# A change to a kernel

A Trainium2 kernel in Tile. Each change is traced through the code before it is run; then its result is given, and at the end why.

## The inputs

From the reference program:

~~~python
D_MODEL = 1024
BATCH = 1
SEQ = 256
DEPTH = 2
N_GROUPS = 4
GROUP_WIDTH = D_MODEL // N_GROUPS
MIX_WIDTH = N_GROUPS * GROUP_WIDTH
HEAD_DIM = 64
GROUP_HEADS = GROUP_WIDTH // HEAD_DIM
N_IN_SLICES = 10
ROPE_THETA = 10000.0
MOBA_BLOCK = 256
MOBA_TOPK = 3
MOBA_QCHUNK = 16
DILATED_CONFIGS = ((128, 1), (512, 4), (2048, 16))
GMLP_CHUNK = 128
GMLP_GROUPS = 4
CONV_WIDTH = 31
D_FF_DENSE = 2816
N_EXPERTS = 8
TOP_K = 2
D_FF_EXPERT = 3584
MOE_ROW_BLOCK = 256
N_DENSE_LAYERS = (DEPTH + 1) // 2
N_MOE_LAYERS = DEPTH // 2
NORM_EPS = 1e-6
NEG_INF = -1e30
ATTN_SCALE = HEAD_DIM ** -0.5
kernel_name = 'hybrid_moba_dilated_gmlp_conformer_moe_block'
~~~

The reference program's inputs, by name, type and shape:

~~~text
x: float32 [1, 256, 1024]
c: float32 [1, 1024]
positions: int32 [1, 256]
ada_w: float32 [2, 1024, 6144]
ada_b: float32 [2, 6144]
mix_pre_g: float32 [2, 1024]
mix_post_g: float32 [2, 1024]
ffn_pre_g: float32 [2, 1024]
ffn_post_g: float32 [2, 1024]
w_in: float32 [2, 1024, 2560]
w_out: float32 [2, 1024, 1024]
group_out_g: float32 [2, 4, 256]
gmlp_ws: float32 [2, 4, 128, 128]
gmlp_b: float32 [2, 4, 128]
conv_w: float32 [2, 31, 256]
conv_b: float32 [2, 256]
conv_ln_g: float32 [2, 256]
conv_ln_b: float32 [2, 256]
ffn_w_gate: float32 [1, 1024, 2816]
ffn_w_up: float32 [1, 1024, 2816]
ffn_w_down: float32 [1, 2816, 1024]
router_w: float32 [1, 1024, 8]
router_b: float32 [1, 8]
moe_w_gate: float32 [1, 8, 1024, 3584]
moe_w_up: float32 [1, 8, 1024, 3584]
moe_w_down: float32 [1, 8, 3584, 1024]
~~~

## The kernel

This version passes the check below. Parts that the changes do not touch are left out, as marked.

~~~python
import math
from contextlib import ExitStack, contextmanager
from functools import partial
import numpy as _np
import concourse.bass as bass
import concourse.tile as tile
from concourse import mybir
from concourse._compat import with_exitstack
F = mybir.dt.float32
FR = mybir.dt.float32r
I32 = mybir.dt.int32
AF = mybir.ActivationFunctionType
OP = mybir.AluOpType
P = 128
D = 1024
S = 256
KC = D // P
NL = 2
EPS = 1e-6
HD = 64
NE = 8
FF = 2816
FE = 3584
CW = 31
UN = 2048
HU = UN // 2
RAW = 3
RAW2 = 7
HL = 6
NPOOL = 12
RAW1 = 1
F1 = 2
XC = 0
R1 = 4
CH = True
LATE = 2
OVER = 2
AHEAD = 2
MAN = {mybir.EngineType.Pool}
ALL = {mybir.EngineType.Pool, mybir.EngineType.PE, mybir.EngineType.DVE, mybir.EngineType.Activation}
BIG = 3.0e38
ADA_V = tuple((1, s) for s in (0, 1, 3, 4))
VEC = {}
# ... lines 44 to 50 left out
NV = _o
# ... lines 52 to 60 left out
ROWS = {}
# ... lines 62 to 65 left out
NROW = _o
def fr(ap):
    return ap.bitcast(FR)
@with_exitstack
def kernel_body(ctx: ExitStack, tc: tile.TileContext, a: dict):
    nc = tc.nc
    V, A, G, T, SY = nc.vector, nc.scalar, nc.gpsimd, nc.tensor, nc.sync
    const = ctx.enter_context(tc.tile_pool(name="const", bufs=1))
    rawp = ctx.enter_context(tc.tile_pool(name="rawp", bufs=RAW))
    hip = ctx.enter_context(tc.tile_pool(name="hip", bufs=HL))
    lop = ctx.enter_context(tc.tile_pool(name="lop", bufs=HL))
    small = ctx.enter_context(tc.tile_pool(name="small", bufs=3))
    mmp = ctx.enter_context(tc.tile_pool(name="mmp", bufs=4, space=bass.MemoryType.PSUM))
    trp = ctx.enter_context(tc.tile_pool(name="trp", bufs=2, space=bass.MemoryType.PSUM))
    accp = ctx.enter_context(tc.tile_pool(name="accp", bufs=2, space=bass.MemoryType.PSUM))
    gatep = ctx.enter_context(tc.tile_pool(name="gatep", bufs=1))
    sqp = ctx.enter_context(tc.tile_pool(name="sqp", bufs=1))
    hTp = ctx.enter_context(tc.tile_pool(name="hTp", bufs=1))
    early = ExitStack()
    pre = early.enter_context(tc.tile_pool(name="pre", bufs=1))
    rawp1 = early.enter_context(tc.tile_pool(name="rawp1", bufs=RAW1))
    con = const.tile([P, NCON], F, name="con")
    con2 = pre.tile([P, NCON2], F, name="con2")
    vec = pre.tile([P, NV], F, name="vec")
    rows = pre.tile([P, NROW], F, name="rows")
    rbias = const.tile([P, NE], F, name="rbias")
    posi = const.tile([P, 2], I32, name="posi")
    x = const.tile([P, 2, D], F, name="x")
    gw = pre.tile([P, NL, 4, P], F, name="gw")
    half_ = const.tile([P, 4], F, name="half")
    G.memset(half_, -0.5)
    def cn(n):
        o, w = CON[n] if n in CON else CON2[n]
        return (con if n in CON else con2)[:, o:o + w]
    def vc(n, i, w=KC):
        o = VEC[n][0] + i
        return vec[:, o:o + w]
    ident, ones = cn("ident"), cn("ones")
    def mm_t(name):
        return mmp.tile([P, 512], F, name=name, tag="mm")
    def tr_t(name):
        return trp.tile([P, 4, P], F, name=name, tag="tr")
    def acc_t(name):
        return accp.tile([P, 512], F, name=name, tag="acc")
    def raw_tile(pool):
        return pool.tile([P, UN], F, name="raw", tag="raw")
    ring = {"n": 0, "slots": [rawp] * RAW + [rawp1] * RAW1, "ready": []}
    def load(src):
        if ring["ready"]:
            return ring["ready"].pop(0)
        t = raw_tile(ring["slots"][ring["n"] % len(ring["slots"])])
        ring["n"] += 1
        SY.dma_start(t, src)
        return t
    spill = {}
    def part(raw, i, later=None):
        if spill:
            hi, lo = spill["parts"][i]
        else:
            hi = hip.tile([P, HU], F, name="hi", tag="hi")
            lo = lop.tile([P, HU], F, name="lo", tag="lo")
        A.copy(fr(hi), raw[:, i * HU:(i + 1) * HU])
        def low():
            V.tensor_sub(fr(lo), raw[:, i * HU:(i + 1) * HU], hi)
        low() if later is None else later.append(low)
        return hi, lo
    def split(src):
        raw = load(src)
        return [part(raw, i) for i in range(2)]
    region = ExitStack()
    def order(engines):
        region.close()
        region.enter_context(tc.manual_schedule(engines=engines))
    done = []
    @contextmanager
    def behind():
        with ExitStack() as s:
            for ins in done:
                s.enter_context(tc.issue_after(ins.ins))
            yield
    units = []
    ahead = {"half": 0, "raw": None, "parts": {}, "taken": 0}
    def half(later=None):
        u, i = divmod(ahead["half"], 2)
        if u < len(units):
            if i == 0:
                ahead["raw"] = load(units[u])
            ahead["parts"].setdefault(u, []).append(part(ahead["raw"], i, later))
            ahead["half"] += 1
    def take():
        u = ahead["taken"]
        ahead["taken"] += 1
        return ahead["parts"].pop(u)
    def mms(todo):
        for ps, xh, xl, w, off, n, first, last in todo:
            hi, o = w[off // HU][0], off % HU
            T.matmul(ps, fr(xh), fr(hi[:, o:o + n]), start=first, stop=False)
            T.matmul(ps, fr(xl), fr(hi[:, o:o + n]), start=False, stop=False)
        for ps, xh, xl, w, off, n, first, last in todo:
            lo, o = w[off // HU][1], off % HU
            T.matmul(ps, fr(xh), fr(lo[:, o:o + n]), start=False, stop=last)
    def rsqrt(dst, ms, k, mul, add):
        t = small.tile([P, k], F, name="nt", tag="nt")
        if isinstance(mul, float):
            ins = V.tensor_scalar(t, ms, mul, add, op0=OP.mult, op1=OP.add)
        else:
            ins = V.scalar_tensor_tensor(t, ms, add, mul, op0=OP.add, op1=OP.add)
        G.tensor_tensor(dst, t, half_[:, :k], op=OP.pow)
        return ins
    def meansq(dst, src, n, of):
        junk = sqp.tile([P, n], F, name="junk", tag="junk")
        return A.activation(junk, src, AF.Square, scale=of ** -0.5, accum_out=dst)
    sil = pre.tile([P, KC], F, name="sil")
    sil32 = pre.tile([P, KC, 32], F, name="sil32")
    sc = pre.tile([P, 2, 2, 32], F, name="sc")
    mod = const.tile([P, NL, 6, KC], F, name="mod")
    def silu_c():
        V.tensor_scalar(sil, vc("c", 0), 0.5, None, op0=OP.mult)
        th = small.tile([P, KC], F, name="cth", bufs=1)
        A.activation(th, sil, AF.Tanh)
        V.scalar_tensor_tensor(sil, th, 1.0, sil, op0=OP.add, op1=OP.mult)
        V.tensor_copy(sil32, sil[:, :, None].to_broadcast([P, KC, 32]))
    def angles():
        with tc.tile_pool(name="ang", bufs=1) as angp:
            posf = angp.tile([P, 2], F, name="posf")
            V.tensor_copy(posf, posi)
            ang = angp.tile([P, 2, 32], F, name="ang")
            for b in range(2):
                V.tensor_scalar(ang[:, b, :], vc("freq", 0, 32), posf[:, b:b + 1], None, op0=OP.mult)
            MAGIC = 12582912.0
# ... lines 196 to 198 left out
            for i, ph in enumerate((0.25, 0.0)):
                k = angp.tile([P, 2, 32], F, name=f"k{i}")
# ... lines 201 to 203 left out
                r = angp.tile([P, 2, 32], F, name=f"r{i}")
# ... lines 205 to 211 left out
    def ada_done(l, s):
        m = mod[:, l, s, :]
        V.tensor_add(m, m, vc("ada_b", (l * 6 + s) * KC))
        if s in (1, 4):
            V.scalar_tensor_tensor(m, m, 1.0, vc("mix_pre" if s == 1 else "ffn_pre", l * KC),
                                   op0=OP.add, op1=OP.mult)
        elif s in (2, 5):
            V.tensor_mul(m, m, vc("mix_post" if s == 2 else "ffn_post", l * KC))
    def ada_v(l, ss):
        for s in ss:
            for u in range(4):
                raw = load(a["ada_w"][l, s, u])
                for j in range(2):
                    k = 2 * u + j
                    junk = spare["pool"].tile([P, D], F, name="ajunk", tag="ajunk", bufs=1)
                    V.tensor_tensor_reduce(junk, raw[:, j * D:(j + 1) * D], spare["sil"], 1.0, 0.0, OP.mult, OP.add,
                                           accum_out=mod[:, l, s, k:k + 1])
                if u == 3:
                    ada_done(l, s)
                yield
    def ada_t(l, s, bank, raws=None):
        ps = bank("aps")
# ... lines 234 to 241 left out
        acc = sqp.tile([P, D], F, name="arow", tag="k4", bufs=2)
# ... lines 243 to 252 left out
    def in_rows(g, cols):
        for n in range(2):
            ps = tr_t("gps")
            for k in range(4):
                dg = small.tile([P, P], F, name="diag", tag="diag")
                V.tensor_scalar(dg, ident, cols[:, 4 * n + k:4 * n + k + 1], None, op0=OP.mult)
                T.matmul(ps[:, k, :], ones, dg, start=True, stop=True)
            A.copy(g[:, n * 512:(n + 1) * 512], ps.rearrange("p a b -> p (a b)"))
    def gate_rows(l, s):
        g = gatep.tile([P, D], F, name="gate", tag="gate")
        in_rows(g, mod[:, l, s, :])
        return g
    def prenorm(l, f):
        hT = [hTp.tile([P, KC, S], F, name=f"hT{i}", tag=f"hT{i}") for i in range(2)]
        xn = {}
        def scale(b):
            st = small.tile([P, 4], F, name="pst", tag="pst")
            for n in range(2):
                sq = meansq(st[:, n:n + 1], x[:, b, n * 512:(n + 1) * 512], 512, D)
            rsqrt(st[:, 2:3], st[:, 0:1], 1, st[:, 1:2], EPS)
            xn[b] = sqp.tile([P, D], F, name="xn", tag="k4", bufs=2)
            for g in range(2):
                sl = slice(g * 512, (g + 1) * 512)
                ins = V.tensor_scalar(xn[b][:, sl], x[:, b, sl], st[:, 2:3], None, op0=OP.mult)
            return ins, sq
        def turn(b):
            hf = sqp.tile([P, KC, P], F, name="hfl", tag="k4", bufs=2)
# ... lines 280 to 295 left out
    def firstnorm(l, f, pool):
        hT, scale, _ = prenorm(l, f)
        xT = pool.tile([P, KC, S], F, name="xT0")
        def before():
            for b in range(2):
                st = small.tile([P, 4], F, name="pst", tag="pst")
                for n in range(2):
                    meansq(st[:, n:n + 1], x[:, b, n * 512:(n + 1) * 512], 512, D)
                rsqrt(st[:, 2:3], st[:, 0:1], 1, st[:, 1:2], EPS)
                xn = sqp.tile([P, D], F, name="xn", tag="k4", bufs=2)
                for g in range(2):
                    sl = slice(g * 512, (g + 1) * 512)
                    V.tensor_scalar(xn[:, sl], x[:, b, sl], st[:, 2:3], None, op0=OP.mult)
                for g in range(2):
                    ps = tr_t("xps")
                    for k in range(4):
                        T.transpose(ps[:, k, :], xn[:, (4 * g + k) * P:(4 * g + k + 1) * P], ident)
                    V.tensor_copy(xT[:, 4 * g:4 * g + 4, b * P:(b + 1) * P], ps)
        def after():
            for g in range(4):
                fl = sqp.tile([P, 2, S], F, name="fl", tag="k4", bufs=2)
# ... lines 317 to 327 left out
    def postnorm(b, y, g, out=None, beside=lambda: None):
        st = small.tile([P, 4], F, name="qst", tag="qst")
        tt = sqp.tile([P, D], F, name="pnt", tag="k4", bufs=2)
# ... lines 331 to 336 left out
        for n in range(2):
            sl = slice(n * 512, (n + 1) * 512)
            V.scalar_tensor_tensor(x[:, b, sl], tt[:, sl], st[:, 2:3], x[:, b, sl], op0=OP.mult, op1=OP.add)
            if out is not None:
                SY.dma_start(out[:, sl], x[:, b, sl])
    def finish(scale, turn, fill, last, y, g):
        last(0)
        postnorm(0, y(0), g())
# ... lines 345 to 349 left out
        for fn in fill[:F1]:
# ... lines 351 to 355 left out
        turn(1)
        def rest():
            for fn in fill[F1:]:
                fn()
        return rest
    def mixer(l, hT, pending, close, spare):
        with ExitStack() as s:
            mp = s.enter_context(tc.tile_pool(name=f"mx{l}", bufs=1))
            m2 = s.enter_context(tc.tile_pool(name=f"mx2{l}", bufs=2))
            mix = mp.tile([P, 2, D], F, name="mix")
            qk = mp.tile([P, 2, 4, S], F, name="qk", tag="qk")
            qkT = [qk[:, i] for i in range(2)]
            vs = mp.tile([P, 2, 512], F, name="vs")
            xp = mp.tile([P, 2, CW - 1 + S], F, name="xp")
# ... lines 370 to 372 left out
            def proj(n, b, u, w):
                if u == 0:
                    ps[n, b] = mm_t("proj")
                for j in (0, 2):
                    mms([(ps[n, b], hT[0][:, 4 * u + jj, b * P:(b + 1) * P], hT[1][:, 4 * u + jj, b * P:(b + 1) * P], w,
                          jj * 512, 512, u + jj == 0, 4 * u + jj == KC - 1) for jj in (j, j + 1)])
            def rope_a(i, b):
                t1 = m2.tile([P, 8, 2, 32], F, name="t1", tag="w5", bufs=3)
                t2 = m2.tile([P, 8, 2, 32], F, name="t2", tag="w5", bufs=3)
                for f, t in enumerate((t1, t2)):
                    V.tensor_tensor(t.rearrange("p h j i -> p (h j) i"),
                                    ps[1 + i, b].rearrange("p (g i) -> p g i", g=16),
                                    sc[:, f, b, None, :].to_broadcast([P, 16, 32]), op=OP.mult)
                r = m2.tile([P, 8, 2, 32], F, name="roped", tag="w5", bufs=3)
                for j in range(2):
                    V.tensor_tensor(r[:, :, j, :], t1[:, :, j, :], t2[:, :, 1 - j, :], op=OP.add if j else OP.subtract)
                at["rope", i, b] = r
            def rope_b(i, b):
                tp = tr_t("qkp")
                rf = at["rope", i, b].rearrange("p h j i -> p (h j i)")
                for k in range(4):
                    T.transpose(tp[:, k, :], rf[:, k * P:(k + 1) * P], ident)
                A.copy(qkT[i][:, :, b * P:(b + 1) * P], tp)
            def cin_a(b):
                tg = m2.tile([P, S], F, name="tg", tag="w2", bufs=4)
                A.activation(tg, ps[0, b][:, S:], AF.Tanh, scale=0.5)
                at["gl", b] = m2.tile([P, S], F, name="gl", tag="w2", bufs=4)
                V.scalar_tensor_tensor(at["gl", b], tg, 1.0, ps[0, b][:, :S], op0=OP.add, op1=OP.mult)
            def cin_b(b):
                tp = tr_t("glp")
                for h in range(2):
                    T.transpose(tp[:, h, :], at["gl", b][:, h * P:(h + 1) * P], ident)
                A.activation(xp[:, :, CW - 1 + b * P:CW - 1 + (b + 1) * P], tp[:, :2, :], AF.Copy, scale=0.5)
            cy = [mp.tile([P, S], F, name=f"cy{h}") for h in range(2)]
            def taps():
                cg = [mp.tile([P, S], F, name=f"cg{h}") for h in range(2)]
                for t in range(CW):
                    for h in range(2):
# ... lines 411 to 414 left out
                        if t == 0:
                            V.tensor_scalar(cy[h], src, w, vc("conv_b", l * 2 + h, 1), op0=OP.mult, op1=OP.add)
                            for tg in range(CW - NPOOL, CW):
# ... lines 418 to 420 left out
                                else:
                                    p = m2.tile([P, S], F, name="cp", tag="cp")
# ... lines 423 to 430 left out
            def cout_a(b):
                if b == 0:
                    at["cst"] = mp.tile([P, 2, 6], F, name="cst")
                    at["cmv"] = mp.tile([P, 2, 2], F, name="cmv")
                    at["crs"] = mp.tile([P, 2], F, name="crs")
# ... lines 436 to 442 left out
                z = m2.tile([P, S], F, name="cz", tag="w2", bufs=4)
# ... lines 444 to 447 left out
                tz = m2.tile([P, S], F, name="tz", tag="w2", bufs=4)
                A.activation(tz, z, AF.Tanh)
                V.scalar_tensor_tensor(mix[:, b, 3 * S:], tz, 1.0, z, op0=OP.add, op1=OP.mult)
            def vcopy(b):
                A.copy(vs[:, b, :], ps[4, b])
            def score(i, b, hs):
                nk = (b + 1) * P
                mask = cn("maskB" if i else "maskA")[:, S - nk:]
                if hs[0] == 0:
                    at["nm", i, b] = small.tile([P, 4], F, name="nm", tag="nm")
                    at["den", i, b] = small.tile([P, 8], F, name="den", tag="den", bufs=4)
                    at["pr", i, b] = mp.tile([P, 4, nk], F, name="pr", tag=f"pr{b}")
                nm, den, pr = at["nm", i, b], at["den", i, b], at["pr", i, b]
                for h in hs:
# ... lines 462 to 465 left out
                    s_ = m2.tile([P, S], F, name="s_", tag="w2", bufs=4)
# ... lines 467 to 470 left out
            def probs(i, b):
                pr = at["pr", i, b]
                pt = at["pt", i, b] = m2.tile([P, 4 * (b + 1), P], F, name="pt", tag=f"pt{b}")
                for g in range(b + 1):
                    tp = tr_t("ptp")
                    for j in range(4):
                        h, kb = divmod(4 * g + j, b + 1)
                        T.transpose(tp[:, j, :], pr[:, h, kb * P:(kb + 1) * P], ident)
                    A.copy(pt[:, 4 * g:4 * g + 4, :], tp)
            def values(i, b):
                pt, den = at["pt", i, b], at["den", i, b]
                o = acc_t("o")
                for h in range(4):
                    for kb in range(b + 1):
                        T.matmul(o[:, h * HD:(h + 1) * HD], pt[:, h * (b + 1) + kb, :],
                                 vs[:, kb, i * S + h * HD:i * S + (h + 1) * HD], start=kb == 0, stop=kb == b)
                V.reciprocal(den[:, 4:], den[:, :4])
                V.tensor_mul(mix[:, b, i * S:(i + 1) * S].rearrange("p (h d) -> p h d", h=4),
                             o[:, :S].rearrange("p (h d) -> p h d", h=4),
                             den[:, 4:, None].to_broadcast([P, 4, HD]))
            def gmlp_a(b):
                if b == 0:
                    at["gst"] = mp.tile([P, 2, 6], F, name="gst")
                    at["gmv"] = mp.tile([P, 2, 2], F, name="gmv")
                    at["grs"] = mp.tile([P, 2], F, name="grs")
                    at["gel"] = mp.tile([P, 2, 512], F, name="gel")
                st, mv, rs, gel = at["gst"], at["gmv"], at["grs"], at["gel"]
                p = ps[3, b]
                sq = m2.tile([P, 512], F, name="gsq", tag="w5", bufs=3)
# ... lines 500 to 506 left out
            def gmlp_b(b):
                mv, rs, gel = at["gmv"], at["grs"], at["gel"]
                vn = m2.tile([P, S], F, name="vn", tag="w2", bufs=4)
# ... lines 510 to 514 left out
                zb = m2.tile([P, S], F, name="zb", tag="w2", bufs=4)
# ... lines 516 to 518 left out
                V.scalar_tensor_tensor(mix[:, b, 2 * S:3 * S], zb, 0.5, gel[:, b, :S], op0=OP.mult, op1=OP.mult)
            mT = {}
            def group_a(g, b):
                st = small.tile([P, 2], F, name="mst", tag="mst")
                m = mix[:, b, g * S:(g + 1) * S]
                meansq(st[:, 0:1], m, S, S)
                rsqrt(st[:, 1:2], st[:, 0:1], 1, 1.0, EPS)
                V.tensor_scalar(m, m, st[:, 1:2], None, op0=OP.mult)
            def group_b(g, b):
                m = mix[:, b, g * S:(g + 1) * S]
                if not mT:
                    mT[0] = mp.tile([P, KC, S], F, name="mTh", tag="qk")
                    mT[1] = mp.tile([P, KC, S], F, name="mTl")
                tp = tr_t("mxp")
                for k in range(2):
                    T.transpose(tp[:, k, :], m[:, k * P:(k + 1) * P], ident)
                for k in range(2):
                    kk = 2 * g + k
                    gg = vc("group_g", l * KC + kk, 1)
                    h_ = mT[0][:, kk, b * P:(b + 1) * P]
                    A.activation(fr(h_), tp[:, k, :], AF.Copy, scale=gg)
                    V.scalar_tensor_tensor(fr(mT[1][:, kk, b * P:(b + 1) * P]), tp[:, k, :], gg, h_,
                                           op0=OP.mult, op1=OP.subtract)
            acc = {}
            def out_proj(g, b, w, first, last):
                if first:
                    acc[b] = [mm_t("wo2") for _ in range(2)]
                for k in range(2):
                    sl = (slice(None), 2 * g + k, slice(b * P, (b + 1) * P))
                    mms([(acc[b][n], mT[0][sl], mT[1][sl], w, k * D + n * 512, 512, first and k == 0,
                          last and k == 1) for n in range(2)])
            conv = taps()
            def tap(n):
                for _ in range(n):
                    next(conv, None)
            gt = {}
            def gate():
                gt[0] = gate_rows(l, 2)
# ... lines 557 to 575 left out
            def slot(j):
                for fn, *args in side.get(j, []):
                    fn(*args)
                with ExitStack() as first:
                    if j < 4:
                        first.enter_context(behind())
                    for fn in spare.get(j, []):
                        fn()
                    half()
# ... lines 585 to 604 left out
            w0, w1 = take(), take()
            def last(b):
                if b == 0:
                    slot(24)
                out_proj(0, b, w0, False, False)
                if b == 0:
                    slot(25)
                out_proj(1, b, w1, False, True)
            return close(last, lambda b: acc[b], lambda: gt[0])
    def dense(l, hT, pending, close, spare):
        with ExitStack() as s:
            fp = s.enter_context(tc.tile_pool(name="ffn", bufs=1))
            f2 = spare["pool"] = s.enter_context(tc.tile_pool(name="ffn2", bufs=2))
            aT = [fp.tile([P, FF // P, S], F, name=f"aT{i}") for i in range(2)]
# ... lines 619 to 621 left out
            spare["sil"] = fp.tile([P, D], F, name="silr")
            def slot():
                j = pos["j"]
                pos["j"] += 1
                for fn, *args in later.pop(j, []):
                    fn(*args)
                with ExitStack() as first:
                    if j < 4:
                        first.enter_context(behind())
                    for fn in spare.get(j, []):
                        fn()
                    half()
            def soon(d, *fn):
                later.setdefault(pos["j"] + d, []).append(fn)
            def gu(i, n, m, u, b, w):
# ... lines 637 to 650 left out
            def silu(i, n, b, p):
                res[i, b] = f2.tile([P, 512], F, name="g_", tag="g_", bufs=4)
                A.activation(res[i, b][:, :n], p[:, :n], AF.Silu)
            def times(i, n, b, p):
                V.tensor_mul(res[i, b][:, :n], res[i, b][:, :n], p[:, :n])
            def turned(i, n, b):
                tp = tr_t("atp")
                for k in range(n // P):
                    T.transpose(tp[:, k, :], res[i, b][:, k * P:(k + 1) * P], ident)
                sl = (slice(None), slice(4 * i, 4 * i + n // P), slice(b * P, (b + 1) * P))
                A.copy(fr(aT[0][sl]), tp[:, :n // P, :])
                V.tensor_sub(fr(aT[1][sl]), tp[:, :n // P, :], aT[0][sl])
# ... lines 663 to 684 left out
            def dn(u, b, w):
                for j in range(2):
                    k = 2 * u + j
                    sl = (slice(None), k, slice(b * P, (b + 1) * P))
                    mms([(acc[b][n], aT[0][sl], aT[1][sl], w, j * D + n * 512, 512, k == 0, k == FF // P - 1)
                         for n in range(2)])
# ... lines 691 to 695 left out
            wl = [take(), take()]
            def last(b):
                for u in range(2):
                    if b == 0:
                        slot()
                    dn(nu - 2 + u, b, wl[u])
            return close(last, lambda b: acc[b], lambda: spare["gate"])
    lg = const.tile([P, 2, NE], F, name="lg")
    rx = const.tile([P, 2], F, name="rx")
    above = const.tile([P, 2, NE], F, name="above")
    sel = const.tile([P, 2, NE], F, name="sel")
    rank = const.tile([P, 2, NE], F, name="rank")
    wr = const.tile([P, KC, NE], F, name="wr")
    psr = {}
    def router(l):
        ws = pre.tile([P, KC, NE], F, name="ws")
        cs = pre.tile([P, NE], F, name="cs")
        w = vc("router", 0, KC * NE).rearrange("p (k e) -> p k e", k=KC)
        V.tensor_tensor(wr, w, mod[:, l, 4, :, None].to_broadcast([P, KC, NE]), op=OP.mult)
        V.tensor_tensor(ws, w, mod[:, l, 3, :, None].to_broadcast([P, KC, NE]), op=OP.mult)
        V.tensor_reduce(cs, ws.rearrange("p k e -> p e k"), axis=mybir.AxisListType.X, op=OP.add)
        cp = tr_t("cps").rearrange("p a b -> p (a b)")
        T.matmul(cp[:, :NE], ones, cs, start=True, stop=True)
        V.tensor_add(rbias, rbias, cp[:, :NE])
        psr["xt"] = hTp.tile([P, KC, S], F, name="xt", tag="hT1")
    def turnx(b, beside=lambda: None):
        st = small.tile([P, 4], F, name="rst", tag="pst")
        ps = [tr_t("rps") for _ in range(2)]
# ... lines 724 to 733 left out
    def logits(b):
        if b == 0:
            psr["lg"] = acc_t("logits")
        p = psr["lg"][:, b * NE:(b + 1) * NE]
        for k in range(KC):
            T.matmul(p, psr["xt"][:, k, b * P:(b + 1) * P], wr[:, k, :], start=k == 0, stop=k == KC - 1)
        psr[b] = p
    def choose(b):
        V.scalar_tensor_tensor(lg[:, b, :], psr[b], rx[:, b:b + 1], rbias, op0=OP.mult, op1=OP.add)
        bc = [P, NE, NE]
        g2 = small.tile([P, 2, NE, NE], F, name="ge", tag="diag")
# ... lines 745 to 758 left out
    def ranks(b):
        V.tensor_copy(rank[:, b], psr["rank"][:, b * NE:(b + 1) * NE])
    def to_router(last, y, g):
        last(0)
        postnorm(0, y(0), g())
        turnx(0)
        last(1)
        order(ALL)
        logits(0)
        postnorm(1, y(1), g(), None, lambda: choose(0) if CH else None)
        turnx(1, lambda: None if CH else choose(0))
        ranks(0)
    def moe(l):
        with ExitStack() as s:
            ep = s.enter_context(tc.tile_pool(name="moe", bufs=1))
            e2 = s.enter_context(tc.tile_pool(name="moe2", bufs=2))
            rawp2 = s.enter_context(tc.tile_pool(name="rawp2", bufs=RAW2))
            rawp3 = s.enter_context(tc.tile_pool(name="rawp3", bufs=1))
            ring.update(n=0, slots=[rawp] * RAW + [rawp2] * RAW2 + [rawp3])
            ht = [ep.tile([P, 2, D], F, name=f"ht{i}") for i in range(2)]
            gat = ep.tile([P, 2, NE], F, name="gat")
            cnt = ep.tile([P, 1], I32, name="cnt")
            y = ep.tile([P, 2, D], F, name="y")
            def halves(b, n):
                sl = slice(n * 512, (n + 1) * 512)
                A.activation(fr(ht[0][:, b, sl]), x[:, b, sl], AF.Copy, scale=rx[:, b:b + 1])
                return lambda: V.scalar_tensor_tensor(fr(ht[1][:, b, sl]), x[:, b, sl], rx[:, b:b + 1], ht[0][:, b, sl],
                                                      op0=OP.mult, op1=OP.subtract)
            rp = s.enter_context(tc.tile_pool(name="route", bufs=1))
            m = rp.tile([P, 2], F, name="m")
            def weights():
                sf = sel.rearrange("p b e -> p (b e)")
                cps = tr_t("counts").rearrange("p a b -> p (a b)")
                T.matmul(cps[:, :2 * NE], ones, sf, start=True, stop=True)
                V.tensor_reduce(m, lg, axis=mybir.AxisListType.X, op=OP.max)
                V.tensor_tensor(gat, lg, m[:, :, None].to_broadcast([P, 2, NE]), op=OP.subtract)
# ... lines 795 to 803 left out
            def pipeline(steps, before, late, cut):
                w, later = {}, {}
                for i in range(-AHEAD, len(steps)):
                    if i == late:
                        order(MAN)
                    if i == cut:
                        for fn in later.pop(i, []):
                            fn()
                        overflow([src for src, _, _ in steps[i + AHEAD:]])
                    if i == 1 - AHEAD:
                        before()
                    for fn in later.pop(i, []):
                        fn()
                    if i + AHEAD < len(steps):
                        w[i + AHEAD] = take() if ahead["parts"] else split(steps[i + AHEAD][0])
                    if i < 0:
                        continue
                    _, use, follow = steps[i]
                    use(w.pop(i))
                    for delay, fn in follow:
                        if delay:
                            later.setdefault(i + delay, []).append(fn)
                        else:
                            fn()
                for i in sorted(later):
                    for fn in later[i]:
                        fn()
            def space(name, shape):
                if not spill:
                    return e2.tile(shape, F, name=name, tag=name)
                i = ("disp", "dispT", "eT0", "eT1").index(name)
                return spill["rest"][:, i * 512:i * 512 + shape[1] * P].rearrange("p (a b) -> p a b", b=P)
            def dispatch(e, base):
                oh = space("disp", [P, 2, P])
                ohT = space("dispT", [P, 2, P])
                gs = e2.tile([P, 1], F, name="gs", tag="gs2" if base else "gs")
                xe = hTp.tile([P, 2, KC, P], F, name="xT", tag=f"hT{(OVER + 1 if base else e) % 2}")
                def onehot(b):
                    if base:
                        io = small.tile([P, P], F, name="io", tag="diag")
                        V.tensor_scalar(io, cn("iota"), float(base), None, op0=OP.add)
                    else:
                        io = cn("iota")
                    V.tensor_scalar(fr(oh[:, b, :]), io, rank[:, b, e:e + 1], sel[:, b, e:e + 1],
                                    op0=OP.is_equal, op1=OP.mult)
                def gather(tp, q, b, ks=range(4), js=range(2)):
                    for k in ks:
                        kk = 4 * q + k
                        for i in js:
                            T.matmul(tp[:, k, :], fr(ht[i][:, b, kk * P:(kk + 1) * P]), fr(oh[:, b, :]),
                                     start=k == i == b == 0, stop=k == 3 and i == b == 1)
                def modulate(tp, q, engine):
                    fl = sqp.tile([P, 4, P], F, name="fl", tag="k4", bufs=2)
                    for k in range(4):
                        sc_, sh_ = mod[:, l, 4, 4 * q + k:4 * q + k + 1], mod[:, l, 3, 4 * q + k:4 * q + k + 1]
                        if engine is V:
                            V.tensor_scalar(fl[:, k, :], tp[:, k, :], sc_, sh_, op0=OP.mult, op1=OP.add)
                        else:
                            A.activation(fl[:, k, :], tp[:, k, :], AF.Identity, scale=sc_, bias=sh_)
                    return fl
                def parts(fl, q):
                    h_ = xe[:, 0, 4 * q:4 * q + 4, :]
                    A.copy(fr(h_), fl)
                    V.tensor_sub(fr(xe[:, 1, 4 * q:4 * q + 4, :]), fl, h_)
                def part(q):
                    tp = tr_t("xTp")
                    for b in range(2):
                        gather(tp, q, b)
                    parts(modulate(tp, q, A), q)
                def route():
                    tp = [mm_t("xTp").rearrange("p (a b) -> p a b", a=4) for _ in range(2)]
                    logits(1)
                    onehot(0)
                    low = []
                    lo = [halves(b, n) for b in range(2) for n in range(2)]
                    half(low)
                    half(low)
                    lo[0]()
                    lo[1]()
                    for q in range(2):
                        gather(tp[q], q, 0)
                    choose(1)
                    lo[2]()
                    ranks(1)
                    onehot(1)
                    lo[3]()
                    low[0]()
                    for q in range(2):
                        gather(tp[q], q, 1)
                    fl = [modulate(tp[0], 0, A), modulate(tp[1], 1, V)]
                    parts(fl[0], 0)
                    parts(fl[1], 1)
                    low[1]()
                    for _ in range(3):
                        half()
                def back():
                    tp = tr_t("ohp")
                    for b in range(2):
                        T.transpose(tp[:, b, :], oh[:, b, :], ident)
                    for b in range(2):
                        T.matmul(tp[:, 2, :1], oh[:, b, :], gat[:, b, e:e + 1], start=b == 0, stop=b == 1)
                    A.copy(fr(ohT), tp[:, :2, :])
                    V.tensor_copy(gs, tp[:, 2, :1])
                return (xe, ohT, gs), [lambda: (onehot(0), onehot(1)), lambda: part(0), lambda: part(1), back, route]
            def scatter(acc, ohT, gs, end, fresh):
                eo = [sqp.tile([P, 2, 512], F, name=f"eo{j}", tag="k4", bufs=2) for j in range(2)]
                def weigh():
                    for n in range(2):
                        A.activation(fr(eo[0][:, n, :]), acc[n], AF.Copy, scale=gs)
                        V.scalar_tensor_tensor(fr(eo[1][:, n, :]), acc[n], gs, eo[0][:, n, :], op0=OP.mult,
                                               op1=OP.subtract)
                def add(b):
                    for n in range(2):
                        sp = end[b][n] if end else tr_t("scp").rearrange("p a b -> p (a b)")
                        for j in range(2):
                            T.matmul(sp, fr(ohT[:, b, :]), fr(eo[j][:, n, :]), start=j == 0 and not end, stop=j == 1)
                        yy = y[:, b, n * 512:(n + 1) * 512]
                        if fresh:
                            A.copy(yy, sp)
                        elif not end:
                            V.tensor_add(yy, yy, sp)
                return [weigh, lambda: add(0), lambda: add(1)]
            def experts(base):
                NT = FE // 512
                es = range(NE)
                steps = []
                st = {"disp": {}, "acc": {}}
                def step(src, use, follow=()):
                    steps.append((src, use, list(follow)))
                def start(e):
                    st["disp"][e], todo = dispatch(e, base)
                    return todo
                def up(e, i, m, u, h):
                    def use(w):
                        xe = st["disp"][e][0]
                        if u == 0:
                            h[m] = mm_t("egu")
                        for j in (0, 2):
                            mms([(h[m], xe[:, 0, 4 * u + jj, :], xe[:, 1, 4 * u + jj, :], w, jj * 512, 512,
                                  u + jj == 0, 4 * u + jj == KC - 1) for jj in (j, j + 1)])
                    return use
                def silu(h):
                    if base:
                        h["act"] = sqp.tile([P, D], F, name="act", tag="k4", bufs=2)[:, :512]
                    else:
                        h["act"] = e2.tile([P, 512], F, name="act", tag="act")
                    A.activation(h["act"], h[0], AF.Silu)
                def times(h):
                    V.tensor_mul(h["act"], h["act"], h[1])
                def turn(h):
                    tp = tr_t("etp")
                    for k in range(4):
                        T.transpose(tp[:, k, :], h["act"][:, k * P:(k + 1) * P], ident)
                    h["aT"] = [space(f"eT{j}", [P, 4, P]) for j in range(2)]
                    h["tp"] = tp
                def part(h):
                    A.copy(fr(h["aT"][0]), h["tp"])
                    V.tensor_sub(fr(h["aT"][1]), h["tp"], h["aT"][0])
                def down(e, i, u, h):
                    def use(w):
                        if i == u == 0:
                            st["acc"][e] = [acc_t("eacc") for _ in range(2)]
                        aT = h["aT"]
                        for j in range(2):
                            k = 4 * i + 2 * u + j
                            mms([(st["acc"][e][n], aT[0][:, 2 * u + j, :], aT[1][:, 2 * u + j, :], w, j * D + n * 512,
                                  512, k == 0, k == FE // P - 1) for n in range(2)])
                    return use
                def spread(e):
                    for fn in scatter(st["acc"][e], *st["disp"][e][1:], st.get("end") if e == NE - 1 else None,
                                      e == base == 0):
                        yield fn()
# ... lines 976 to 993 left out
                for n in range(len(tiles) + 1):
# ... lines 995 to 1010 left out
                    if n:
# ... lines 1012 to 1014 left out
                        for u in range(2):
                            follow = []
                            if i == NT - 1 and u == 1:
                                d = {}
                                follow = [(1, lambda d=d, e=e: d.update(g=spread(e)))]
                                follow += [(t, lambda d=d: next(d["g"])) for t in (1, 2, 3)]
                            step(a["moe_dn"][e, 2 * i + u], down(e, i, u, hs[n - 1]), follow)
                steps[-1][2].insert(0, (0, lambda: st.update(end=sums())))
                def begin():
                    todo = start(0)
                    todo[4]()
                    steps[0][2].extend([(1, weights), (2, todo[3])])
                pipeline(steps, begin, LATE, cut)
            def overflow(srcs):
                gt.append(gate_rows(l, 5))
                region.close()
                ready = []
                for src in srcs[:RAW2]:
                    ready.append(raw_tile(rawp2))
                    SY.dma_start(ready[-1], src)
                over = nc.values_load(cnt[0:1, 0:1], min_val=0, max_val=S,
                                      skip_runtime_bounds_check_because="a count of tokens")
                with tc.If(over > P):
                    spill.update(parts=[(hip.tile([P, HU], F, name="hi", tag="hi"),
                                         lop.tile([P, HU], F, name="lo", tag="lo")) for _ in range(2)],
                                 rest=raw_tile(rawp3))
                    ring.update(n=0, slots=[rawp])
                    experts(P)
                    spill.clear()
                ring.update(n=0, slots=[rawp] * RAW + [rawp3] + [rawp2] * RAW2, ready=ready)
                order(MAN)
            def sums():
                ps = [[mm_t("end") for _ in range(2)] for _ in range(2)]
                for b in range(2):
                    for n in range(2):
                        T.matmul(ps[b][n], ident, y[:, b, n * 512:(n + 1) * 512], start=True, stop=False)
                last.extend(ps)
                return ps
            last, gt = [], []
            experts(0)
            region.close()
            for b in range(2):
                postnorm(b, last[b], gt[0], a["out"][b * P:(b + 1) * P, :])
    outs = (2, 3, 0, 1)
    units += [a["w_in"][0, n, u] for n in range(5) for u in range(2)] + [a["w_out"][0, g] for g in outs]
    units += [a["ffn_gu"][m, 2 * i + u] for i in range(6) for m in range(2) for u in range(2 if i < 5 else 1)]
    units += [a["ffn_dn"][u] for u in range(FF // S)]
    units += [a["w_in"][1, n, u] for n in range(5) for u in range(2)] + [a["w_out"][1, g] for g in outs]
    units += [a["moe_gu"][m, 0, u] for m, u in ((0, 0), (0, 1), (1, 0))]
    def step(g):
        return lambda: next(g, None)
    def chain(*gs):
        for g in gs:
            yield from g
# ... lines 1069 to 1077 left out
    with tc.tile_pool(name="fnp", bufs=1) as fnp:
        hT, before, after = firstnorm(0, 0, fnp)
        ada = ada_t(0, 1, acc_t, raws)
        for _ in range(4):
# ... lines 1082 to 1085 left out
        for _ in ada_t(0, 0, acc_t):
# ... lines 1087 to 1091 left out
        SY.dma_start(rows, bass.AP(tensor=a["rows"].tensor, offset=a["rows"].offset, ap=[[0, P], [1, NROW]]))
        SY.dma_start(rbias, bass.AP(tensor=a["router_b"].tensor, offset=a["router_b"].offset, ap=[[0, P], [1, NE]]))
# ... lines 1094 to 1106 left out
    def gate():
        spare["gate"] = gate_rows(0, 5)
# ... lines 1109 to 1173 left out
def kernel(**inputs):
# ... lines 1175 to 1180 left out
    for name, v in _layout(inputs).items():
        arrays[f"in_{name}_dram"] = v
        aps[name] = nc.dram_tensor(f"in_{name}_dram", v.shape, _mybir.dt.from_np(v.dtype), kind="ExternalInput").ap()
    aps["out"] = nc.dram_tensor("out_0_dram", (S, D), _mybir.dt.float32, kind="ExternalOutput").ap()
# ... lines 1185 to 1189 left out
~~~

## The check

Each version is built for the chip and then run in the instruction-level simulator with its race detector on. The run must end, and the outputs must be finite and agree with the reference within bounds. A version can fail by a data race, a semaphore race, a deadlock, NaN or inf, wrong values, a read of memory that it has not written, or a refusal by the build. The simulator fills memory that was never written with NaN and refuses most reads of bytes that still belong to an earlier tile. Tile gives a tile its slot at its first write; tiles of one tag take their slots in the order in which the code first writes them, while other ready work may be reordered; a deadlock over slots is found when the kernel is built.

## Change 1, to the kernel above

~~~diff
--- before.py
+++ after.py
@@ -24,11 +24,14 @@
 CW = 31
 UN = 2048
 HU = UN // 2
-RAW = 3
-RAW2 = 7
-HL = 6
+RAW = 4
+RAW2 = 6
+HL = 5
 NPOOL = 12
 RAW1 = 1
+ONCE = 3
+R0 = 2
+RW = 11
 F1 = 2
 XC = 0
 R1 = 4
@@ -109,13 +112,21 @@
         return accp.tile([P, 512], F, name=name, tag="acc")
     def raw_tile(pool):
         return pool.tile([P, UN], F, name="raw", tag="raw")
-    ring = {"n": 0, "slots": [rawp] * RAW + [rawp1] * RAW1, "ready": []}
+    ring = {"n": 0, "rows": 0, "last": None, "slots": [rawp] * RAW + [rawp1] * RAW1, "ready": []}
     def load(src):
         if ring["ready"]:
             return ring["ready"].pop(0)
-        t = raw_tile(ring["slots"][ring["n"] % len(ring["slots"])])
-        ring["n"] += 1
-        SY.dma_start(t, src)
+        slots = ring["slots"]
+        i = ring["n"] % len(slots)
+        if callable(slots[i]):
+            t = slots.pop(i)()
+        else:
+            t = raw_tile(slots[i])
+            ring["n"] += 1
+        with ExitStack() as s:
+            if ring["last"] and ring["n"] <= ring["rows"]:
+                s.enter_context(tc.issue_after(ring["last"].ins))
+            ring["last"] = SY.dma_start(t, src)
         return t
     spill = {}
     def part(raw, i, later=None):
@@ -365,6 +376,7 @@
             mix = mp.tile([P, 2, D], F, name="mix")
             qk = mp.tile([P, 2, 4, S], F, name="qk", tag="qk")
             qkT = [qk[:, i] for i in range(2)]
+            mTl = mp.tile([P, KC, S], F, name="mTl")
             vs = mp.tile([P, 2, 512], F, name="vs")
             xp = mp.tile([P, 2, CW - 1 + S], F, name="xp")
             G.memset(xp[:, :, :CW - 1], 0.0)
@@ -528,7 +540,7 @@
                 m = mix[:, b, g * S:(g + 1) * S]
                 if not mT:
                     mT[0] = mp.tile([P, KC, S], F, name="mTh", tag="qk")
-                    mT[1] = mp.tile([P, KC, S], F, name="mTl")
+                    mT[1] = mTl
                 tp = tr_t("mxp")
                 for k in range(2):
                     T.transpose(tp[:, k, :], m[:, k * P:(k + 1) * P], ident)
@@ -772,13 +784,16 @@
         with ExitStack() as s:
             ep = s.enter_context(tc.tile_pool(name="moe", bufs=1))
             e2 = s.enter_context(tc.tile_pool(name="moe2", bufs=2))
-            rawp2 = s.enter_context(tc.tile_pool(name="rawp2", bufs=RAW2))
+            yp = s.enter_context(tc.tile_pool(name="yp", bufs=1, reuse_waits="tile"))
             rawp3 = s.enter_context(tc.tile_pool(name="rawp3", bufs=1))
-            ring.update(n=0, slots=[rawp] * RAW + [rawp2] * RAW2 + [rawp3])
+            rawp2 = s.enter_context(tc.tile_pool(name="rawp2", bufs=RAW2, reuse_waits="tile"))
+            SL = [rawp] * R0 + [rawp2] * RAW2 + [rawp] * (RAW - R0) + [rawp3]
+            if ONCE & 1: SL.append(lambda: raw_tile(yp))
+            if ONCE & 2: SL.append(lambda: hTp.tile([P, UN], F, name="raw", tag="hT1"))
+            ring.update(n=0, slots=SL, rows=RW)
             ht = [ep.tile([P, 2, D], F, name=f"ht{i}") for i in range(2)]
             gat = ep.tile([P, 2, NE], F, name="gat")
             cnt = ep.tile([P, 1], I32, name="cnt")
-            y = ep.tile([P, 2, D], F, name="y")
             def halves(b, n):
                 sl = slice(n * 512, (n + 1) * 512)
                 A.activation(fr(ht[0][:, b, sl]), x[:, b, sl], AF.Copy, scale=rx[:, b:b + 1])
@@ -809,13 +824,13 @@
                     if i == cut:
                         for fn in later.pop(i, []):
                             fn()
-                        overflow([src for src, _, _ in steps[i + AHEAD:]])
+                        overflow([src for src, _, _ in steps[i + AHEAD - 1:]])
                     if i == 1 - AHEAD:
                         before()
                     for fn in later.pop(i, []):
                         fn()
-                    if i + AHEAD < len(steps):
-                        w[i + AHEAD] = take() if ahead["parts"] else split(steps[i + AHEAD][0])
+                    for k in range(i + AHEAD - (i == cut), min(i + AHEAD + (i != cut - 1), len(steps))):
+                        w[k] = take() if ahead["parts"] else split(steps[k][0])
                     if i < 0:
                         continue
                     _, use, follow = steps[i]
@@ -829,10 +844,7 @@
                     for fn in later[i]:
                         fn()
             def space(name, shape):
-                if not spill:
-                    return e2.tile(shape, F, name=name, tag=name)
-                i = ("disp", "dispT", "eT0", "eT1").index(name)
-                return spill["rest"][:, i * 512:i * 512 + shape[1] * P].rearrange("p (a b) -> p a b", b=P)
+                return spill[name] if name in spill else e2.tile(shape, F, name=name, tag=name)
             def dispatch(e, base):
                 oh = space("disp", [P, 2, P])
                 ohT = space("dispT", [P, 2, P])
@@ -917,7 +929,9 @@
                         sp = end[b][n] if end else tr_t("scp").rearrange("p a b -> p (a b)")
                         for j in range(2):
                             T.matmul(sp, fr(ohT[:, b, :]), fr(eo[j][:, n, :]), start=j == 0 and not end, stop=j == 1)
-                        yy = y[:, b, n * 512:(n + 1) * 512]
+                        if fresh and b == n == 0:
+                            y.append(yp.tile([P, 2, D], F, name="y", tag="raw"))
+                        yy = y[0][:, b, n * 512:(n + 1) * 512]
                         if fresh:
                             A.copy(yy, sp)
                         elif not end:
@@ -1028,29 +1042,33 @@
             def overflow(srcs):
                 gt.append(gate_rows(l, 5))
                 region.close()
-                ready = []
-                for src in srcs[:RAW2]:
-                    ready.append(raw_tile(rawp2))
-                    SY.dma_start(ready[-1], src)
+                ready, pools = [], ring["slots"]
+                while len(ready) < min(RAW + RAW2, len(srcs)):
+                    if pools[ring["n"] % len(pools)] is rawp3:
+                        ring["n"] += 1
+                    else:
+                        ready.append(load(srcs[len(ready)]))
+                n = ring["n"]
                 over = nc.values_load(cnt[0:1, 0:1], min_val=0, max_val=S,
                                       skip_runtime_bounds_check_because="a count of tokens")
+                for name, k in (("disp", 2), ("dispT", 2), ("eT0", 4), ("eT1", 4)):
+                    spill[name] = space(name, [P, k, P])
+                spill["parts"] = [(hip.tile([P, HU], F, name="hi", tag="hi"),
+                                   lop.tile([P, HU], F, name="lo", tag="lo")) for _ in range(2)]
                 with tc.If(over > P):
-                    spill.update(parts=[(hip.tile([P, HU], F, name="hi", tag="hi"),
-                                         lop.tile([P, HU], F, name="lo", tag="lo")) for _ in range(2)],
-                                 rest=raw_tile(rawp3))
-                    ring.update(n=0, slots=[rawp])
+                    ring.update(n=0, slots=[rawp3], rows=0)
                     experts(P)
-                    spill.clear()
-                ring.update(n=0, slots=[rawp] * RAW + [rawp3] + [rawp2] * RAW2, ready=ready)
+                spill.clear()
+                ring.update(n=n, slots=pools, ready=ready)
                 order(MAN)
             def sums():
                 ps = [[mm_t("end") for _ in range(2)] for _ in range(2)]
                 for b in range(2):
                     for n in range(2):
-                        T.matmul(ps[b][n], ident, y[:, b, n * 512:(n + 1) * 512], start=True, stop=False)
+                        T.matmul(ps[b][n], ident, y[0][:, b, n * 512:(n + 1) * 512], start=True, stop=False)
                 last.extend(ps)
                 return ps
-            last, gt = [], []
+            last, gt, y = [], [], []
             experts(0)
             region.close()
             for b in range(2):
~~~

### Trace

1. Hunks in order.
   - Constants: `RAW` 3→4, `RAW2` 7→6, `HL` 6→5, plus new `ONCE`, `R0`, `RW`.
   - `load`: slots may be callables that are popped, and the first `rows` loads are chained with `issue_after`.
   - `mTl` has its `tile()` call moved up in pool `mp`.
   - `moe`: new pool `yp`, `rawp2` opened after `rawp3`, a new slot list, and `y` no longer in `ep`.
   - `pipeline`: the split of step cut+1 is deferred past `overflow`.
   - `space`/`overflow`: spill tiles come from `e2`, overflow weights come from `rawp3`, and up to ten preloads go through `load`.
   - `scatter`/`sums`: `y` becomes a list with one tile of tag "raw" in `yp`.

2. Space. A raw tile is 2048*4 = 8192 bytes per partition and a hi or lo tile is 4096. The global pools change by +8192 - 2*4096 = 0. In `moe`, `RAW2` gives back 8192, and `y` moves from `ep` to `yp` at the same 8192. No phase grows.

3. Ring by hand. `SL` is rawp×2, rawp2×6, rawp×2, rawp3, which makes 11, then two lambdas at indices 11 and 12. Loads 1 to 11 take n from 0 to 11. Load 12 has n=11 and len 13, so index 11 is the `yp` lambda; it is popped and n stays 11. Load 13 has len 12 and index 11 is now the hT1 lambda, popped as well. Load 14 has 11 % 11 = 0, which is rawp. No index is skipped, and each pool appears exactly as often as it has buffers.

4. Chain. `ring["n"] <= ring["rows"]` holds for n=1..11 and for both popped loads, and is false from n=12. Each edge goes from a later load to an earlier one, all on `SY`. Can an earlier load wait on something a later one feeds? Its slot is freed by splits or by phases that come earlier in the code. Inside the If `rows=0` and n≥1, so no edge crosses the block.

5. The hT1 load. The earlier holder is `psr["xt"]`, last read by `logits(1)` in `route`, which runs at i=-1. Three steps come from `units`, at least one of which may be loaded under the old ring, so load 13 serves roughly step 13 or 14. Its shape [P, 2048] has the bytes of [P, KC, S]. The next holder is `xe` of expert 1. An expert has 7*(4+2)=42 steps, and the place where `start(1)` is called is left out. The raw tile is split long before the later part of expert 0. Tag order then follows code order: xt, raw, xe1.

6. `y`. The raw tile in `yp` is load 12 and is read by its split. `y` is first written by `A.copy(yy, sp)` for e=0, b=n=0, under `fresh`, after all 42 steps of expert 0. All four b,n blocks are copied before any add, since expert 0 alone is fresh. `y[0]` in `sums` and in the overflow refers to this tile. The inner run has `base=P`, so `e == base == 0` is false and no second `y` is appended.

7. HL=5 against the look-ahead. In `pipeline`, w[i], w[i+1] and w[i+2] are six halves, and all are written in code before `use(i)`. The sixth `A.copy(fr(hi), ...)` must wait for PE to release the first half of w[i]. Is that a cycle? `use(i)` reads half 0 in its first `mms` (offsets 0 and 512) and, in an `up` step, needs `xe` and w[i]. Neither is produced by A after that copy.

8. The same under `order(ALL)`, in `route`. The trailing three `half()` calls come after `parts(fl[0], 0)` and `parts(fl[1], 1)`, so `xe` is complete on A and V before the blocking copy. PE's next work is `use(0)`. The banks of its `mm_t("egu")` come from out_proj results already consumed by `postnorm(1)`, or from `xTp` tiles consumed by `modulate`. So PE frees half 0 and A resumes. At i=1, `split` blocks until `use(1)`, which is ready too. From i=2 only Pool is fixed.

9. The end of the mixer. `w0, w1` are four halves. `slot(24)` and `slot(25)` add more, the sixth among them, while `out_proj(0, 1, w0)` comes only in `last(1)`, after `postnorm(0)` and `turnx(0)`. With both A and PE fixed in code order this would be a cycle: the copy blocks postnorm's A work, PE's transposes wait for that, and `last(1)` sits behind them. But `to_router` calls `order(ALL)` only after `last(1)`, which suggests that a looser order is in force before it; the calls that set it are left out. With A free, postnorm's work may pass the waiting copy. The same question stands for `finish`, whose middle is left out. This is the main remaining risk, and no printed line shows a cycle.

10. `pipeline` bounds. Normal i: range(i+2, i+3). At i=cut-1: range(cut+1, cut+1), empty. At i=cut: range(cut+1, cut+3), two splits, after `overflow`. At i=len-2: range(len, len), empty. Every step gets one w, and w[cut+1] exists before `use(cut+1)`. Could `cut - 1` meet None in the inner run? An inner run through this look-ahead would overwrite the single `spill["parts"]` before use, so the omitted overflow branch must drive its steps in another way; its lines are left out.

11. Preloads. `steps[i + AHEAD - 1:]` starts at cut+1, matching the deferred split. The loop takes ten tiles, skipping the `rawp3` entry by `ring["n"] += 1`: 4 rawp + 6 rawp2. All older raws have their splits already emitted, so slots come free. `ready` is consumed in order by `load`, and `n` is restored afterwards. Inside the If `ring["ready"]` is empty, so `load` really takes `rawp3`.

12. Spill tiles. Live at cut are w[cut]'s two hi and two lo; the spill parts add two each, 4 ≤ 5. That is what the deferral buys. In `e2` each tag has two buffers. `OVER + 1` gives the overflow `xe` tag hT1, which fits a cut inside expert 2 (hT0) before expert 3 is dispatched. Then one `ohT` is live and the second slot is free. For eT0/eT1, one is live at the cut. The exact cut is left out. Shapes [P,2,P] and [P,4,P] match the callers.

13. Does filling `spill` before the If disturb anything? Between that and `spill.clear()` only the conditional runs, and the names resolve to the new tiles. Their first writes lie inside the block, through `onehot`, `back`, `part` and the split, as do their reads, so the untaken path reads nothing unwritten.

14. `mTl` keeps its one tile. `mT[1] = mTl` is written by `group_b` before out_proj reads it, and `mTh` still takes tag "qk".

15. Weighing. Ring arithmetic, loop bounds, tile lifetimes and space all close. The riskiest point is the sixth half under `HL = 5`. In the expert pipeline it closes by `use(i)` needing only earlier work, and at the mixer's end it rests on `order(ALL)` coming after `last(1)`. `reuse_waits="tile"` leaves finer waits to the builder. The forecast is a pass, with a slot deadlock as the main alternative.

Verdict before the run: it passes the check (chance of passing: 70 in 100).

### Result

The version deadlocked.

~~~text
DeadlockException: Deadlock detected!
Tile disp_6255 (needed by I-6281, InstTensorScalarPtr from kernel.py::859) is waiting for a slot of tag 'disp' (without tag= or offset=, a tile's tag is its name) of pool 'moe2' (bufs=2); all of that tag's slots are held by disp_4479, disp_5147.
Tile hi_4503 (needed by I-4505, InstTensorCopy from kernel.py::138) is waiting for a slot of tag 'hi' (without tag= or offset=, a tile's tag is its name) of pool 'hip' (bufs=5); all of that tag's slots are held by hi_4224, hi_4276, hi_4282, hi_4322, hi_4500.
Tile diag_6993 (needed by I-6994, InstTensorScalarPtr from kernel.py::269) is waiting for a slot of tag 'diag' (without tag= or offset=, a tile's tag is its name) of pool 'small' (bufs=3); all of that tag's slots are held by diag_6984, diag_6987, diag_6990.
Tile raw_4902 (needed by I-4903, InstDMACopy from kernel.py::129) is waiting for a slot of tag 'raw' (without tag= or offset=, a tile's tag is its name) of pool 'rawp' (bufs=4); all of that tag's slots are held by raw_4498, raw_4595, raw_4777, raw_4810.
Tile raw_4956 (needed by I-4957, InstDMACopy from kernel.py::129) is waiting for a slot of tag 'raw' (without tag= or offset=, a tile's tag is its name) of pool 'rawp2' (bufs=6); all of that tag's slots are held by raw_4629, raw_4652, raw_4675, raw_4707, raw_4731, raw_4754.
Tile raw_5151 (needed by I-5152, InstDMACopy from kernel.py::129) is waiting for a slot of tag 'raw' (without tag= or offset=, a tile's tag is its name) of pool 'rawp3' (bufs=1); all of that tag's slots are held by raw_4832.
If the tiles on a line above must be live at the same time, raise bufs= for their tag or give some of them another tag.
  line 1203, in kernel: with _tile.TileContext(nc) as tc:
~~~

## Trying a fix

The fault is in `route`, earlier than step 8 looked. `hi_4503` (I-4505) is a half's `A.copy`. It follows `hi_4500` with no subtraction numbered between, so it is the second `half(low)`. `hi_4224`, `hi_4276`, `hi_4282` and `hi_4322` are likely the first two expert units; with `hi_4500` they fill the five slots. Under `order(ALL)` the copy blocks ScalarE before `modulate(tp[0], 0, A)` and the copies in `parts`. These complete `xe`, which `use(0)` needs before it can free the first half. `HL = 5` set this off; six slots sufficed before. The other lines likely wait downstream. With `HL = 5` kept, the repair can put the sixth copy behind both `parts`. Moving that half there keeps `HL = 5`; its subtraction already stood there.

~~~diff
--- before.py
+++ after.py
@@ -890,5 +890,4 @@
                     lo = [halves(b, n) for b in range(2) for n in range(2)]
                     half(low)
-                    half(low)
                     lo[0]()
                     lo[1]()
@@ -906,6 +905,5 @@
                     parts(fl[0], 0)
                     parts(fl[1], 1)
-                    low[1]()
-                    for _ in range(3):
+                    for _ in range(4):
                         half()
                 def back():
~~~

Five halves are copied before `xe` is complete, and five slots exist. The sixth copy then waits only for the first `mms` of `use(0)`, whose operands are ready. The call count stays 1 + 4 = 5, and unit 2 is whole before its `take()`. At i=1 the split waits for `use(1)`, which is ready too. The main risk is a hidden fault at the overflow, where the spill tiles now share the two slots per tag of `moe2`. Chance of passing: 69 in 100.

The patched version passed the check.

The run confirms that moving the sixth half's copy behind both `parts` lifts the cycle with `HL = 5` kept; the patched version was not run on a chip. This cures the fault. It gives up the early copy of that one half beside the gathers. The pass also bears out the guess, marked likely, that the other slot lines followed from this one. No printed line shows another place to mend.

## Why change 1 failed

The rule comes from the text of the check and the message: a tile takes its slot at its first write, and a cycle over slots stops the build. A copy that waits for a slot must not stand, in an engine's fixed order, ahead of work that the slot's release needs.

On a chip. The build stops while the instructions are being ordered, so no program exists and nothing reaches a chip.

On a chip. The build stops while the instructions are being ordered, so no program exists and nothing reaches a chip.

The trace in hindsight. Step 8 went wrong. It examined only "The trailing three `half()` calls" and concluded that "`xe` is complete on A and V before the blocking copy". It passed over the two `half(low)` calls, printed in the same function before the gathers, `modulate` and `parts`. The `low` argument delays only `V.tensor_sub`; `A.copy` is issued at once. Three units give six halves, so if four were made before, the second `half(low)` is the sixth, and the trailing three calls find `u < len(units)` false and do nothing. Some of the calls that would make those four lie in left-out lines; the count is read from the five holders in the message.

Step 7 said of `xe` and w[i]: "Neither is produced by A after that copy." For step 0 that is false, since `parts` writes `xe` on A later.

Step 15 repeated the closure for the expert pipeline, which fails for step 0 in the same way. Step 9 looked for this kind of cycle at the mixer's end; the patched version leaves those lines alone and passes, so the risk named there was not a second fault.

To carry over. When a change lowers the `bufs` of a look-ahead ring, count the live tiles at every prefetch call inside a region with fixed engine order, and check whether the consumer that frees a slot needs, directly or through other engines, a later instruction of the same engine. A deferred second half of a helper, such as `later` in `part`, does not defer its first write.
